# A change to a kernel

A Trainium2 kernel in Tile. Each change is traced through the code before it is run; then its result is given, and at the end why.

## The inputs

From the reference program:

~~~python
D_MODEL = 1024
BATCH = 1
SEQ = 512
DEPTH = 2
DEC_BATCH = 1
DEC_SEQ = 32
PAST_LEN = 512
CHUNK = 64
N_MEM = 256
MEM_HEADS = 4
MEM_HEAD_DIM = D_MODEL // MEM_HEADS
D_FF = 2816
LRU_WIDTH = D_MODEL // 2
LRU_BLOCKS = 8
LRU_BLOCK = LRU_WIDTH // LRU_BLOCKS
CONV_WIDTH = 4
LRU_C = 8.0
RET_HEADS = 4
RET_WIDTH = D_MODEL // 2
RET_HEAD_DIM = RET_WIDTH // RET_HEADS
ROPE_BASE = 10000.0
L0_IN = 2 * LRU_WIDTH + 4 * RET_WIDTH
RWKV_HEAD = 64
RWKV_HEADS = D_MODEL // RWKV_HEAD
LORA_W = 64
LORA_A = 64
LORA_G = 128
LN_EPS = 1e-5
RWKV_GN_EPS = 64e-5
ALPHA = (2 * DEPTH) ** 0.25
BETA = (8 * DEPTH) ** -0.25
kernel_name = "hybrid_streaming_encoder_step"
~~~

The reference program's inputs, by name, type and shape:

~~~text
x_prompt: float32 [1, 512, 1024]
x_sample: float32 [1, 32, 1024]
mem_prompt: float32 [1, 256, 1024]
state_conv0: float32 [1, 3, 512]
state_lru0: float32 [1, 512]
state_ret0: float32 [1, 4, 128, 128]
state_shift1: float32 [1, 1, 1024]
state_wkv1: float32 [1, 16, 64, 64]
cache_mem_k: float32 [2, 1, 256, 4, 256]
cache_mem_v: float32 [2, 1, 256, 4, 256]
ln_g: float32 [2, 4, 1024]
ln_b: float32 [2, 4, 1024]
ffn_up: float32 [2, 2, 1024, 5632]
ffn_down: float32 [2, 2, 2816, 1024]
xa_q: float32 [2, 1024, 1024]
xa_k: float32 [2, 1024, 1024]
xa_v: float32 [2, 1024, 1024]
xa_o: float32 [2, 1024, 1024]
l0_w_in: float32 [1024, 3072]
l0_conv_w: float32 [4, 512]
l0_conv_b: float32 [512]
l0_lru_wa: float32 [8, 64, 64]
l0_lru_ba: float32 [512]
l0_lru_wx: float32 [8, 64, 64]
l0_lru_bx: float32 [512]
l0_lru_lambda: float32 [512]
l0_ret_gn_g: float32 [512]
l0_ret_gn_b: float32 [512]
l0_w_out: float32 [1024, 1024]
l1_mu: float32 [6, 1024]
l1_w_rkv: float32 [3, 1024, 1024]
l1_w0: float32 [1024]
l1_w1: float32 [1024, 64]
l1_w2: float32 [64, 1024]
l1_a0: float32 [1024]
l1_a1: float32 [1024, 64]
l1_a2: float32 [64, 1024]
l1_g1: float32 [1024, 128]
l1_g2: float32 [128, 1024]
l1_k_k: float32 [1024]
l1_k_a: float32 [1024]
l1_r_k: float32 [16, 64]
l1_gn_g: float32 [1024]
l1_gn_b: float32 [1024]
l1_w_out: float32 [1024, 1024]
~~~

## The kernel

This version passes the check below. Parts that the changes do not touch are left out, as marked.

~~~python
import math
from bisect import bisect_right, insort
from contextlib import contextmanager
import numpy as np
import concourse.bass as bass
import concourse.tile as tile
from concourse import mybir
from concourse.hw_specs import get_activation_tables
F32 = mybir.dt.float32
F32R = mybir.dt.float32r
I32 = mybir.dt.int32
AF = mybir.ActivationFunctionType
ALU = mybir.AluOpType
PSUM = bass.MemoryType.PSUM
# ... lines 15 to 28 left out
PE = 42
# ... lines 30 to 46 left out
def const_arrays():
    c = {}
    c["ident"] = np.eye(128, dtype=np.float32)
# ... lines 50 to 59 left out
    mk = np.where(df >= 0, np.exp(lg[:, None, None] * np.maximum(df, 0.0)), 0.0) * sc
    c["rmask"] = np.ascontiguousarray(mk.transpose(1, 0, 2), np.float32)
# ... lines 62 to 70 left out
    c["bones"] = bo
    c["cent"] = (np.eye(128) - bo / 64).astype(np.float32)
    s = np.arange(32)[:, None]
    t = np.arange(32)[None, :]
    m = np.zeros((128, 64), np.float32)
    m[64:96, :32] = t >= s
# ... lines 77 to 82 stand in the diff
    inv = np.stack([-1 * ((k > r) & same(8)), -1 * ((k < r) & same(8)), (k > r) & same(16) & ~same(8), (k > r) & ~same(16), r == k],
                   1).astype(np.float32)
    c["winv"] = np.tile(inv, (4, 1, 1))
    sg = np.ones((128, 1), np.float32)
    sg[32:64] = sg[96:] = -1.0
    c["sgn"] = sg
    return c
class Event:
    def __init__(self):
        self.set, self.at = False, 0.0
    def __call__(self):
        return self.set
    def fire(self, K):
        self.set, self.at = True, K.end
class Res:
    def __init__(self, K, items):
        self.K, self.free = K, [(0.0, k, t) for k, t in enumerate(items)]
        self.n = len(self.free)
    def take(self, n=1):
        while True:
            yield lambda: len(self.free) >= n
            self.free.sort(key=lambda t: t[:2])
            t = self.free[n - 1][0]
            if t <= self.K.now:
                got = [self.pop() for _ in range(n)]
                return got if n > 1 else got[0]
            yield t
    def ready(self):
        return len(self.free) > 0 and min(t[0] for t in self.free) <= self.K.now
    def pop(self, k=0):
        return self.free.pop(k)[2]
    def give(self, *items):
        for t in items:
            self.n += 1
            self.free.append((self.K.end, self.n, t))
# ... lines 118 to 141 left out
class Clock:
    def __init__(self):
        self.lines = {k: (Line(), Line()) for k in ("pe", "v", "a", "g", "hw", "dma")}
        self.cells, self.queues = {}, {}
        self.runs = {k: [] for k in self.lines}
        self.now = self.end = self.last = self.pe_end = 0.0
        self.set = None
    def area(self, ap):
        t = ap.tensor
        if ap.space == DRAM:
            q, f = slice(0, 1), slice(0, 1)
            size = 1
        else:
            (ps, pn), rest = ap.ap[0], ap.ap[1:]
            p0, f0 = divmod(ap.offset, ps)
            size = ps // 32 + 1
            q = slice(p0 // 32, (p0 + pn - 1) // 32 + 1)
            f = slice(f0 // 32, (f0 + sum((n - 1) * st for st, n in rest)) // 32 + 1)
        c = self.cells.get(t.name)
        if c is None:
            c = self.cells[t.name] = np.zeros((2, 4, size))
# ... lines 163 to 173 left out
        if old is not None and old.tensor.name in self.cells:
            c = self.area(new)[0]
            c[1] = self.cells.pop(old.tensor.name).max()
    def op(self, eng, dur, outs, ins, band=0, queue=None):
# ... lines 178 to 184 left out
        lo, hi = self.lines[eng]
        if queue is not None:
# ... lines 187 to 189 left out
            e = lo.put(s + 1000.0, dur) + dur + 900.0
        elif band < 0:
# ... lines 192 to 196 left out
            lo.put(s, dur)
            e = s + dur
        else:
            s = lo.put(t, dur)
# ... lines 201 to 217 left out
class Arena:
    def __init__(self, t, size):
        self.t, self.spans, self.used = t, [(0, size)], {}
# ... lines 221 to 226 left out
        done = []
# ... lines 228 to 241 left out
    def top(self, n):
        e = self.t.shape[1]
# ... lines 244 to 260 left out
    def take(self, *shapes):
        sizes = [int(np.prod(s)) for s in shapes]
        box = []
        def cond():
            if box:
                return True
            got = self.try_take(sizes)
            if got is None:
                return False
            box.extend(got)
            return True
        yield cond
        return self.view(box, shapes)
    def view(self, box, shapes):
        aps = []
        for a, s in zip(box, shapes):
# ... lines 277 to 279 left out
            elif len(s) == 3:
                v = v.rearrange("p (a b c) -> p a b c", a=s[0], b=s[1])
            elif len(s) == 4:
# ... lines 283 to 288 left out
    def take(self, *shapes):
        box = []
        def cond():
            for a in self.parts:
                if not box:
                    got = a.try_take([int(np.prod(s)) for s in shapes])
                    if got is not None:
                        box.append((a, got))
            return bool(box)
        yield cond
        a, got = box[0]
        return a.view(got, shapes)
# ... lines 301 to 309 left out
def free_size(ap):
    n = 1
    for s in ap.shape[1:]:
# ... lines 313 to 316 left out
class Kern(Clock):
# ... lines 318 to 321 left out
        self.tasks = []
        self.uid = self.turn = self.band = 0
        self.tags = {}
    def plan(self, eng, dur, outs, ins, queue=None):
        s = self.op(eng, dur, outs, [t for t in ins if t is not None and not isinstance(t, (int, float))], self.band, queue)
# ... lines 327 to 336 stand in the diff
        k = in_.shape[0]
        self.plan("pe", 109.0, [out], [in_])
        self.nc.tensor.transpose(out, in_, self.ident[k0:k0 + k, k0:k0 + k])
    def _v(self, out, ins, fast=False):
        fast = fast and all(t.space != PSUM for t in ins)
        self.plan("v", 147 + free_size(out) / (1.92 if fast else 0.96), [out], ins)
    def tt(self, out, a, b, op=ALU.mult):
        self._v(out, [a, b])
        self.nc.vector.tensor_tensor(out, a, b, op=op)
    def gtt(self, out, a, b, op=ALU.mult):
        self.plan("g", 190 + free_size(out) * 2.1, [out], [a, b])
        self.nc.gpsimd.tensor_tensor(out, a, b, op=op)
    def ett(self, out, a, b, op=ALU.mult, lag=0.0):
        t = self.now
        for ap in (a, b):
            c, q, f = self.area(ap)
            t = max(t, c[0, q, f].max())
        n = free_size(out)
        dv, dg = 147 + n / 0.96, 190 + n * 2.1
        (lv, hv), (lg, hg) = self.lines["v"], self.lines["g"]
        if self.band < 0:
            lv, lg = hv, hg
        if lg.peek(t, dg) + dg + lag < lv.peek(t, dv) + dv:
            self.gtt(out, a, b, op)
        else:
            self.tt(out, a, b, op)
# ... lines 363 to 371 left out
    def vcopy(self, out, a):
        self._v(out, [a], True)
        self.nc.vector.tensor_copy(out, a)
# ... lines 375 to 380 left out
    def scan(self, out, a, b, ini):
        self.plan("v", 195 + free_size(out) * 2.0, [out], [a, b])
        self.nc.vector.tensor_tensor_scan(out, a, b, ini, op0=ALU.mult, op1=ALU.add)
    def rmax(self, out, a):
        self._v(a, [a])
        self.nc.vector.reduce_max(out, a, axis=mybir.AxisListType.X)
# ... lines 387 to 394 left out
    def act(self, out, a, f=AF.Copy, bias=None, scale=1.0, accum=None):
        dur = (165 if a.space == PSUM else 204) + free_size(out) / 1.2
        dur += 88 * ((bias is not None and not isinstance(bias, float)) + (not isinstance(scale, float)))
        sets = TABLES.get(f)
        if sets and self.set not in sets:
            self.set = sets[0]
            dur += 1283
        self.plan("a", dur, [out] if accum is None else [out, accum], [a])
        kw = {}
        if accum is not None:
            kw["accum_out"] = accum
        if f == AF.Copy and (bias is not None or not isinstance(scale, float)):
            f = AF.Identity
        if bias is None:
            bias = 0.0
        return self.nc.scalar.activation(out, a, f, bias=bias, scale=scale, **kw)
    def dma(self, out, a, queue="sync"):
        n = 4 * int(np.prod(out.shape))
# ... lines 413 to 418 left out
    def sigmoid(self, out, a, bias=None, half=None):
        self.act(out, a, AF.Tanh, bias=half, scale=0.5)
        self.ts(out, out, 0.5, 0.5, op0=ALU.mult, op1=ALU.add)
    def done(self):
        return self.end
# ... lines 424 to 428 left out
    def run(self):
        while self.tasks:
# ... lines 431 to 458 left out
            try:
# ... lines 460 to 462 left out
                elif callable(y):
# ... lines 464 to 466 left out
            except StopIteration:
                t[5].fire(self)
# ... lines 469 to 472 left out
    def setup_weights(self):
        self.slots = Res(self, [self.wslot(k) for k in range(NSLOT)])
        self.raws = Res(self, [self.pool.tile([128, 8, 128], F32, name="wr%d" % k) for k in range(NRAW)])
# ... lines 476 to 482 left out
    def wslot(self, k):
        t = self.slot("W%d" % k, [128, 2, 8, 128], F32R)
        return t[:, 0], t[:, 1], k
    def stream(self, granules, after=(), limit=None, first=0):
# ... lines 487 to 520 left out
    def _split(self, s):
# ... lines 522 to 533 left out
        self.ett(wl[:, :kc, :m], r[:, :kc, :m], wh[:, :kc, :m].bitcast(F32), ALU.subtract, GSP)
# ... lines 535 to 549 left out
    def linear(self, hf, xh, xl, kc=8, m=128):
# ... lines 551 to 553 left out
        ps = yield from self.mmb.take()
        out = ps[:m, :hf.n]
        for c in range(kc):
            self.mm(out, w[0][:, c, :m], xh[:, c], start=c == 0, stop=False)
            self.mm(out, w[1][:, c, :m], xh[:, c], start=False, stop=False)
        for c in range(kc):
            self.mm(out, w[0][:, c, :m], xl[:, c], start=False, stop=c == kc - 1)
        self.release(s, k)
        return ps
    def slot(self, tag, shape, dt=F32):
        self.uid += 1
        t = self.pool.tile(shape, dt, tag=tag, name="%s_%d" % (tag, self.uid))
        self.renew(self.tags.get(tag), t)
        self.tags[tag] = t
        return t
# ... lines 569 to 571 left out
def bc(ap, shape):
    return ap.to_broadcast(shape)
def build(tc, ins, outs, consts, stages=None):
    nc = tc.nc
    K = Kern(tc, ins, outs, consts, stages)
    with tc.tile_pool(name="sb", bufs=1) as pool, tc.tile_pool(name="ps", bufs=1, space=PSUM) as psp, \
            tc.tile_pool(name="dr", bufs=1, space=DRAM) as drp:
        K.pool, K.psp, K.drp = pool, psp, drp
        K.mmb = Res(K, [psp.tile([128, 512], F32, name="mm%d" % k) for k in range(4)])
        K.aux = Res(K, [psp.tile([128, 512], F32, name="ax%d" % k) for k in range(4)])
        K.setup_weights()
        K.ar = Arenas([Arena(pool.tile([128, n], F32, name="arena%d" % k), n) for k, n in enumerate(WORK)])
        K.ar2 = Arenas(K.ar.parts[1:])
# ... lines 585 to 587 left out
def load_params(K):
    nc, i = K.nc, K.i
    yield event(K, "x", "B")
    K.bones = K.pool.tile([128, 128], F32, name="bonest")
    K.dma(K.bones, K.c["bones"])
    K.cent = K.pool.tile([128, 128], F32, name="centt")
# ... lines 594 to 596 left out
    one = [("mu", i["l1_mu"].rearrange("i (r p) -> (i r) p", p=128), 48)]
    for n in ("w0", "a0", "k_k", "k_a", "gn_g", "gn_b"):
        one.append((n, i["l1_" + n].rearrange("(r p) -> r p", p=128), 8))
    one.append(("r_k", i["l1_r_k"].rearrange("(r a) b -> r (a b)", a=2), 8))
    groups.append(one)
    two = [("conv_w", i["l0_conv_w"].rearrange("j (r p) -> (j r) p", p=128), 16)]
# ... lines 603 to 609 left out
    K.pv = K.pool.tile([128, tot], F32, name="pv")
    col = 0
    for g in groups:
# ... lines 613 to 615 left out
        for n, ap, k in g:
            K.dma(st[r:r + k], ap)
            VEC[n] = col + r
            r += k
        ps = yield from K.aux.take()
        K.tr(ps[:, :r], st[:r])
        K.vcopy(K.pv[:, col:col + r], ps[:, :r])
        K.aux.give(ps)
        blk.free()
        col += r
    K.lng2 = K.pool.tile([128, 64], F32, name="lng2")
    K.ts(K.lng2, K.pv[:, VEC["ln_g"]:VEC["ln_g"] + 64], -0.5)
    K.gng2 = K.pool.tile([128, 8], F32, name="gng2")
    K.ts(K.gng2, vec(K, "gn_g", 0, 8), -4.0)
def vec(K, n, a, k=1):
    c = VEC[n] + a
    return K.pv[:, c:c + k]
def setup_consts(K):
    nc, pool, c = K.nc, K.pool, K.c
    K.ident = pool.tile([128, 128], F32, name="identt")
    K.dma(K.ident, c["ident"])
    K.ones = pool.tile([128, 128], F32, name="onest")
    K.memset(K.ones, 1.0 / D)
    K.eps = pool.tile([128, 4], F32, name="epst")
    K.memset(K.eps[:, 0:1], EPS)
    K.memset(K.eps[:, 1:2], 64 * GN_EPS)
def program(K):
    setup_consts(K)
    A, B = Half("A", NA, 0), Half("B", NB, NA)
    K.A, K.B = A, B
    i = K.i
    gran = []
    def add(ap, m0, m1, k0, k1):
        for m in range(m0, m1, 128):
            gran.append((ap[k0:k1, m:m + 128], (k1 - k0) // 128, 128))
    def ffn(l, e):
        up, dn = i["ffn_up"][l, e], i["ffn_down"][l, e]
        for j0, j1 in PIECES:
            for j in range(j0, j1):
                add(up, j * 128, j * 128 + 128, 0, D)
                add(up, FF + j * 128, FF + j * 128 + 128, 0, D)
            add(dn, 0, D, j0 * 128, j1 * 128)
    def sq(ap):
        add(ap, 0, D, 0, D)
    st = K.stages
    at = {}
    for name in st:
        at[name] = [len(gran)]
# ... lines 664 to 666 left out
        elif name[:3] == "mix" and l == 0:
# ... lines 668 to 679 left out
    K.go = False
    streams(K, gran, at)
    K.ev = {}
    K.params = K.spawn(load_params(K))
    K.ov = K.pool.tile([128, 48], F32, name="ov")
    K.memset(K.ov, 0.0)
    K.mix0 = []
    K.qt, K.fetch = Res(K, ["Q0", "Q1", "P0", "P1"]), Res(K, [0, 1, 2])
# ... lines 688 to 690 left out
        K.mix0 = [event(K, "mix0", "A"), event(K, "mix0", "B")]
    if "mix1" in st:
        K.spawn(setup_mix1(K))
    K.keys, K.vals = Res(K, []), Res(K, [])
    if not any(x[:2] == "xa" for x in st):
        give_kv(K, "VA", "VB")
    K.memkv = K.spawn(mem_kv(K), 9) if any(x[:2] == "xa" for x in st) else None
# ... lines 698 to 703 left out
    for first, ahead, last, more in SOLO:
# ... lines 705 to 748 left out
def split(K, hi, lo, src, k=0):
# ... lines 750 to 754 left out
def load_x(K, h):
# ... lines 756 to 764 left out
    for src, t0, m, st in parts:
        K.dma(st[:m], src)
    K.go = True
    yield
    for src, t0, m, st in parts:
        for q in range(2):
            ps = yield from K.aux.take()
            p3 = ps.rearrange("p (a b) -> p a b", a=4)
# ... lines 773 to 787 left out
    for dst, t0, m in parts:
# ... lines 789 to 791 left out
        for (dst, t0, m), blk in zip(parts, blks):
# ... lines 793 to 810 left out
    ps = yield from K.aux.take()
# ... lines 812 to 851 left out
def out_piece(K, h, j, ps, first=True, last=True):
    if last and j >= PUSH:
        K.task[7] = K.band = -1
# ... lines 855 to 867 left out
    elif j in (1, 5):
# ... lines 869 to 877 left out
        K.act(cm, out, scale=2.0)
# ... lines 879 to 896 left out
def rsqrt2(K, out, v, tmp, eps=None):
    if eps is None:
        K.act(tmp, v, AF.Ln)
    else:
        K.act(tmp, v, AF.Ln, bias=K.eps[:, eps:eps + 1])
    K.act(out, tmp, AF.Exp, scale=-0.5)
    K.tt(tmp, out, out)
    if eps is None:
        K.tt(tmp, tmp, v)
    else:
        K.stt(tmp, v, (EPS, 64 * GN_EPS)[eps], tmp, ALU.add, ALU.mult)
    K.stt(out, tmp, -3.0, out, ALU.add, ALU.mult)
def post_ln(K, h, l, e, whole=False, final=False):
    n, x = h.n, h.x
    col = (l * 4 + e) * 8
    yield K.params
    K.task[7] = -1
    yield K.done()
    bank = yield from K.aux.take()
    bank2 = None if 2 * n <= 512 else (yield from K.mmb.take())
    pm, ps = bank[:, :n], bank[:, n:2 * n] if bank2 is None else bank2[:, :n]
# ... lines 918 to 955 left out
    K.task[7] = 0
    yield d
def mem_kv(K):
# ... lines 959 to 971 left out
    ps = K.mmb.pop()
    K.kt = [K.drp.tile([1024, 256], F32, name="kt%d" % l) for l in range(2)]
    K.vt = [K.drp.tile([256, 1024], F32, name="vt%d" % l) for l in range(2)]
    blk = yield from K.ar.take((1024,))
    st, = blk
    for t in range(2):
        K.dma(st, i["mem_prompt"][0, t * 128:t * 128 + 128])
        p3 = ps.rearrange("p (a b) -> p a b", a=4)
        for q in range(2):
            for c in range(4):
                K.tr(p3[:, c], st[:, (q * 4 + c) * 128:(q * 4 + c) * 128 + 128])
            hi, lo = mh[:, q * 4:q * 4 + 4, t * 128:t * 128 + 128], ml[:, q * 4:q * 4 + 4, t * 128:t * 128 + 128]
# ... lines 984 to 989 left out
    for g, ap in enumerate(gran):
# ... lines 991 to 1007 left out
        p3 = ps[:, 256:].rearrange("p (a b) -> p a b", a=2)
# ... lines 1009 to 1031 left out
    for hd in range(4):
# ... lines 1033 to 1057 left out
        ps = yield from K.linear(h, hh, hl)
        yield from out_piece(K, h, j, ps)
        yield
def attend(K, h, l, hd, q, hh, hl, c0, m, qe, fin):
# ... lines 1062 to 1078 left out
    else:
        ps = yield from K.aux.take()
        p3 = ps.rearrange("p (c n) -> p c n", c=2)
# ... lines 1082 to 1092 left out
    ps = yield from K.aux.take()
# ... lines 1094 to 1118 left out
    ps = yield from K.aux.take()
    p3 = ps.rearrange("p (c n) -> p c n", c=2)
# ... lines 1121 to 1123 left out
    hi, lo = q[:, 0, :, c0:c0 + m], q[:, 1, :, c0:c0 + m]
# ... lines 1125 to 1129 left out
    ps = yield from K.aux.take()
    p3 = ps.rearrange("p (c n) -> p c n", c=2)
# ... lines 1132 to 1136 left out
    hi, lo = hh[:, 2 * hd:2 * hd + 2, c0:c0 + m], hl[:, 2 * hd:2 * hd + 2, c0:c0 + m]
# ... lines 1138 to 1143 left out
def setup_mix0(K):
# ... lines 1145 to 1147 left out
    K.rot = lc[:, 0:1088].rearrange("p (a b) -> p a b", a=2)
    K.rmask = lc[:, 1088:1600].rearrange("p (a b) -> p a b", a=4)
    K.rxi = lc[:, 1600:2112].rearrange("p (a b) -> p a b", a=4)
    K.rzeta = lc[:, 2112:2120]
    K.ret = lc[:, 2120:2632].rearrange("p (a b) -> p a b", a=4)
    K.bd = K.slot("Q0", [128, 2, 4, 128])
    K.ar0 = Arenas([Arena(K.slot(t, [128, 1152]), 1152) for t in ("Q1", "P0", "P1")])
# ... lines 1155 to 1163 left out
    K.tail = K.pool.tile([128, 4, 3], F32, name="tail")
    K.hlast = K.pool.tile([128, 4], F32, name="hlast")
    hb = K.pool.tile([128, 8], F32, name="hb")
    K.ts(hb, vec(K, "lru_ba", 0, 8), 0.5)
    K.hba, K.hbx = hb[:, 0:4], hb[:, 4:8]
# ... lines 1169 to 1172 left out
    ab, u, z, z2, acc, K.nc8 = (q[:, k] for k in range(6))
    K.ts(ab, lam, -1.0)
    K.tt(ab, ab, lam, ALU.max)
    K.act(u, ab, AF.Exp, scale=-1.0)
    K.ts(z, u, 2.0, op0=ALU.add)
# ... lines 1178 to 1180 left out
    K.ts(acc, z2, 1.0 / 19, 1.0 / 17, op0=ALU.mult, op1=ALU.add)
    for k in (15, 13, 11, 9, 7, 5, 3, 1):
        K.tt(acc, acc, z2)
        K.ts(acc, acc, 1.0 / k, op0=ALU.add)
    K.tt(acc, acc, z)
    K.ts(ab, lam, -1.0, 0.0, op0=ALU.mult, op1=ALU.max)
    K.stt(acc, acc, 2.0, ab, ALU.mult, ALU.add)
    K.ts(K.nc8, acc, 8.0)
    K.c8 = K.pool.tile([128, 4], F32, name="c8")
# ... lines 1190 to 1193 left out
    K.qt.give("Q0", "Q1", "P0", "P1")
def event(K, *key):
    return K.ev.setdefault(key, Event())
def mixer0(K, h):
    nc, n = K.nc, h.n
    hh = K.slot("HH" + h.name, [128, 8, n], F32R)
    hl = K.slot("HL" + h.name, [128, 8, n], F32R)
# ... lines 1201 to 1203 left out
    for t in W_IN:
        kind, j = divmod(t, 4)
# ... lines 1206 to 1208 left out
        elif kind in (1, 5):
            blk = yield from K.ar.take((n,))
        elif kind in (2, 3):
# ... lines 1212 to 1214 left out
        ps = yield from K.linear(h, h.xh, h.xl)
        if kind == 0:
            cb = blk.aps[0]
            K.act(cb[:, 3:259], ps[:, :256])
            if isb:
                yield event(K, "tail", j)
                K.vcopy(cb[:, 0:3], K.tail[:, j])
                c0 = VEC["conv0"] + j
                K.vcopy(cb[:, 259:262], K.pv[:, c0:c0 + 9:4])
                K.act(cb[:, 262:294], ps[:, 256:288])
                K.vcopy(K.ov[:, j:j + 9:4], cb[:, 256:259])
                K.vcopy(K.ov[:, 12 + j:12 + j + 9:4], cb[:, 291:294])
                event(K, "tail", "B", j).fire(K)
            else:
                K.memset(cb[:, 0:3], 0.0)
                K.vcopy(K.tail[:, j], cb[:, 256:259])
                event(K, "tail", j).fire(K)
            evs.append(K.spawn(lru(K, h, j, blk, gel, hh, hl)))
        elif kind == 1:
            K.act(blk.aps[0], ps[:, :n], AF.Gelu_apprx_tanh)
            gel[j] = blk
        elif kind == 5:
            K.act(blk.aps[0], ps[:, :n], AF.Tanh, scale=0.5)
            K.stt(blk.aps[0], blk.aps[0], 1.0, ps[:, :n], ALU.add, ALU.mult)
            sil[j] = blk
        elif kind in (2, 3):
# ... lines 1241 to 1245 left out
            K.gtt(sw, sw, sn)
            K.gtt(a, a, sw, ALU.add)
# ... lines 1248 to 1255 left out
    event(K, "mix0", h.name).fire(K)
    yield K.done()
    for j in range(8):
        ps = yield from K.linear(h, hh, hl)
        yield from out_piece(K, h, j, ps)
        yield
def lru(K, h, j, blk, gel, hh, hl):
# ... lines 1263 to 1268 left out
    cw = lambda k: vec(K, "conv_w", k * 4 + j)
    K.act(xc, cb[:, 0:w], AF.Identity, bias=vec(K, "conv_b", j), scale=cw(0))
    for k in (1, 2, 3):
        K.stt(xc, cb[:, k:k + w], cw(k), xc, ALU.mult, ALU.add)
    yield K.done()
    pr, pi = yield from K.aux.take(2)
    K.mm(pr[:, :w], K.bd[:, 0, j], xc)
    K.mm(pi[:, :w], K.bd[:, 1, j], xc)
# ... lines 1277 to 1280 left out
    K.act(t, r, AF.Tanh, scale=K.nc8[:, j:j + 1])
    K.act(r, r, AF.Exp, scale=K.c8[:, j:j + 1])
    K.gtt(xc, xc, g)
    K.tt(g, r, r)
    K.stt(t, g, 1.0, t, ALU.add, ALU.mult)
# ... lines 1286 to 1291 left out
    if isb:
        parts.append((259, 32, vec(K, "lru0", j)))
    for a, m, ini in parts:
        K.scan(g[:, a:a + m], r[:, a:a + m], xc[:, a:a + m], ini)
    if isb:
        K.vcopy(K.ov[:, 24 + j:25 + j], g[:, 255:256])
        K.vcopy(K.ov[:, 28 + j:29 + j], g[:, 290:291])
        event(K, "h", "B", j).fire(K)
    else:
        K.vcopy(K.hlast[:, j:j + 1], g[:, 255:256])
        event(K, "h", j).fire(K)
# ... lines 1303 to 1310 left out
def rsqrt_small(K, out, v, tmp, eps):
    K.ts(v, v, eps, op0=ALU.add)
    K.ts(tmp.bitcast(I32), v.bitcast(I32), 1, op0=ALU.logical_shift_right)
    K.ts(out.bitcast(I32), tmp.bitcast(I32), -1.0, float(0x5f3759df), op0=ALU.mult, op1=ALU.add)
    for _ in range(3):
        K.tt(tmp, out, out)
        K.tt(tmp, tmp, v)
        K.ts(tmp, tmp, -0.5, 1.5, op0=ALU.mult, op1=ALU.add)
        K.tt(out, out, tmp)
def retain(K, h, hd, qb, kb, vb, sil, hh, hl):
# ... lines 1321 to 1323 left out
    k, tmp = kb
    v, = vb
    chunks = [(0, 128), (128, 128)] + ([(256, 32)] if isb else [])
    blk = yield from K.ar0.take((128,), (128,), (128,), (len(chunks), 128), (48,))
    m, vt, kt, o, st = blk
    yield K.done()
    xi = K.rxi[:, hd]
    for t0, L in chunks:
        K.gtt(qx[:, t0:t0 + L], q[:, t0:t0 + L], xi[:, :L])
    s2 = None
    if isb:
        yield event(K, "ret", hd)
# ... lines 1336 to 1338 left out
        K.dma(s2, K.i["state_ret0"][0, hd])
    for ci, (t0, L) in enumerate(chunks):
        zero = not isb and ci == 0
        S = s2 if L == 32 else K.ret[:, hd]
        p1 = yield from K.aux.take()
        K.mm(p1[:L, 0:L], k[:, t0:t0 + L], q[:, t0:t0 + L])
        K.tr(p1[:L, 128:256], v[:, t0:t0 + L])
        K.tr(p1[:L, 256:384], k[:, t0:t0 + L])
        K.tt(m[:L, :L], p1[:L, 0:L], K.rmask[:L, hd, :L])
        K.act(vt[:L], p1[:L, 128:256])
        zc = hd + (4 if L == 32 else 0)
        K.act(kt[:L], p1[:L, 256:384], AF.Identity, scale=K.rzeta[:L, zc:zc + 1])
        K.aux.give(p1)
        yield K.done()
        p2 = yield from K.aux.take()
        K.mm(p2[:L, 0:128], m[:L, :L], vt[:L], stop=zero)
        if not zero:
            K.mm(p2[:L, 0:128], qx[:, t0:t0 + L], S, start=False)
        K.mm(p2[:, 128:256], kt[:L], vt[:L])
        K.act(o[:L, ci], p2[:L, 0:128])
        if zero:
            K.vcopy(S, p2[:, 128:256])
        else:
            K.stt(S, S, float(np.exp(LOG_G[hd].astype(np.float64) * L)), p2[:, 128:256], ALU.mult, ALU.add)
        K.aux.give(p2)
        K.bn(st[:L, 18 + ci * 2:20 + ci * 2], st[:L, ci * 6:ci * 6 + 6], o[:L, ci])
        yield K.done()
    if isb:
        K.gdma(K.o["p_ret"][0, hd], K.ret[:, hd])
        K.gdma(K.o["s_ret"][0, hd], s2)
    else:
        event(K, "ret", hd).fire(K)
    groups = [(128, 0, 2)] + ([(32, 2, 1)] if isb else [])
    for L, c0, c in groups:
        rsqrt_small(K, st[:L, 24 + c0:24 + c0 + c], st[:L, 19 + 2 * c0:20 + 2 * (c0 + c - 1):2], st[:L, 30 + c0:30 + c0 + c], EPS)
    pt = yield from K.aux.take()
    for ci, (t0, L) in enumerate(chunks):
        K.ts(o[:L, ci], o[:L, ci], st[:L, 18 + ci * 2:19 + ci * 2], st[:L, 24 + ci:25 + ci], op0=ALU.subtract, op1=ALU.mult)
    yield K.done()
    for ci, (t0, L) in enumerate(chunks):
        K.tr(pt[:, t0:t0 + L], o[:L, ci])
    K.act(tmp, pt[:, :n], AF.Identity, bias=vec(K, "ret_gn_b", hd), scale=vec(K, "ret_gn_g", hd))
    K.aux.give(pt)
    K.gtt(tmp, tmp, sil[hd].aps[0])
    split(K, hh[:, 4 + hd], hl[:, 4 + hd], tmp)
    for b in (blk, qb, kb, vb, sil[hd]):
# ... lines 1385 to 1388 left out
def setup_mix1(K):
# ... lines 1390 to 1392 left out
    lc = K.slot("LC", [128, 2888])
    K.w2a2, K.g2, K.smask = lc[:, 0:1024], lc[:, 1024:2048], lc[:, 2048:2560]
    K.winv = lc[:, 2560:2720].rearrange("p (k t) -> p k t", k=5)
    K.wmask, K.sgn = lc[:, 2816:2880], lc[:, 2880:2881]
# ... lines 1397 to 1401 left out
    K.dma(K.wmask, c["wmask"])
    K.dma(K.winv, c["winv"])
    K.dma(K.sgn, c["sgn"])
    K.xlast = K.pool.tile([128, 8], F32, name="xlast")
    event(K, "lc1").fire(K)
def lora_weights(K, h):
    yield K.params
    if h is K.A:
        yield lambda: len(K.qt.free) == 4 and len(K.keys.free) == 2 and len(K.vals.free) == 2
        for res in (K.qt, K.keys, K.vals):
            res.free.clear()
        event(K, "l1").fire(K)
    yield event(K, "l1")
    wa, wm, g1, gm = h.l1 = [t[:, a:a + 1024].rearrange("p (c m) -> p c m", c=8)
                             for t in (K.slot(u + h.name, [128, 8 * h.n]) for u in ("HL", "V")) for a in (0, 1024)]
    for t, u, nm, p in ((g1, gm, "l1_g1", 5), (wa[:, :, 0:64], wm[:, :, 0:64], "l1_w1", 3),
# ... lines 1418 to 1420 left out
        K.gtt(u, t, vec(K, "mu", p * 8, 8)[:, :, None].to_broadcast(list(t.shape)))
    event(K, "l1w", h.name).fire(K)
def mixer1(K, h):
# ... lines 1424 to 1428 left out
    dx = K.slot("HH" + h.name, [128, 8, n])
    K.tt(dx[:, :, 1:256], x[:, :, 0:255], x[:, :, 1:256], ALU.subtract)
    if isb:
# ... lines 1432 to 1434 left out
        K.tt(dx[:, :, 256], vec(K, "shift1", 0, 8), x[:, :, 256], ALU.subtract)
        K.vcopy(K.ov[:, 32:40], x[:, :, 255])
        K.vcopy(K.ov[:, 40:48], x[:, :, 287])
        event(K, "shift", "B").fire(K)
    else:
        K.ts(dx[:, :, 0], x[:, :, 0], -1.0)
        K.vcopy(K.xlast, x[:, :, 255])
        event(K, "xlast").fire(K)
    yield
    mu = lambda p, c: vec(K, "mu", p * 8 + c)
    wa, wm, g1, gm = h.l1
    h.tw, h.tg = K.slot("SUM" + h.name, [128, n]), K.slot("TG" + h.name, [128, n])
    for u, v in ((wa, wm), (g1, gm)):
        ps = yield from K.aux.take()
        for c in range(8):
            K.mm(ps[:, :n], u[:, c], x[:, c], start=c == 0, stop=False)
            K.mm(ps[:, :n], v[:, c], dx[:, c], start=False, stop=c == 7)
# ... lines 1452 to 1459 left out
    for p in (2, 1, 0):
        blk = yield from K.ar2.take((2, n))
        for c in range(8):
            xm = blk.aps[0][:, c % 2]
            K.stt(xm, dx[:, c], mu(p, c), x[:, c], ALU.mult, ALU.add)
# ... lines 1465 to 1469 left out
        dst[p] = K.slot({2: "V", 1: "HL", 0: "HH"}[p] + h.name, [128, 8, n])
# ... lines 1471 to 1476 left out
    event(K, "proj", h.name).fire(K)
# ... lines 1478 to 1484 left out
    yh = K.slot("HH" + h.name, [128, 8, n], F32R)
    yl = K.slot("XL" + h.name, [128, 8, n], F32R)
# ... lines 1487 to 1489 left out
        ps = yield from K.linear(h, yh, yl)
        yield from out_piece(K, h, j, ps)
        yield
    h.xh = K.slot("XH" + h.name, [128, 8, n], F32R)
    h.xl = K.slot("XL" + h.name, [128, 8, n], F32R)
def wkv_norm(K, w):
    for b, (h, t0, L) in enumerate(w.blk):
        yield event(K, "chain", b)
        F = 8 * L
        o = h.k[:, :, t0:t0 + L]
        v, q = (w.nb[:, k:k + F].rearrange("p (a b) -> p a b", a=8) for k in (0, 512))
        bv = lambda t: t[:, :, None].to_broadcast([128, 8, L])
        yield K.done()
        ps = yield from w.pl.take()
# ... lines 1504 to 1521 stand in the diff
            K.mm(ps[:, j * L:j * L + L], K.g2[:, j * 128:j * 128 + 128], h.tg[:, t0:t0 + L])
        K.tt(o, o, ps[:, :F].rearrange("p (a b) -> p a b", a=8))
        w.pl.give(ps)
        if b in (3, 8):
            event(K, "wkv", h.name).fire(K)
        yield
def wkv(K):
    nc = K.nc
    A, B = K.A, K.B
    w = K.w = type("W", (), {})()
# ... lines 1532 to 1541 stand in the diff
    w.z2 = [nt[:, 0:512], nt[:, 512:1024]]
    w.tb = [tb[:, 1536:1792], tb[:, 1792:2048], None]
    w.y = [K.slot("Q0", [128, 16, 64]), raws[0].rearrange("p a (b v) -> p (a b) v", v=64)]
# ... lines 1545 to 1551 stand in the diff
    w.nb, w.tb[2] = nb.aps[0][:, :1024], nb.aps[0][:, 1024:]
    w.a = [ar.t[:, top + 512 * k:top + 512 * k + 512] for k in range(5)]
    w.rs = ar.t[:, top + 2560:top + 2816].rearrange("p (g v) -> p g v", g=4)
    a3 = yield from K.aux.take(3)
    m2 = yield from K.mmb.take(2)
    w.cb, w.pl, w.pb = a3[:2], Res(K, a3[2:]), Res(K, m2)
    w.ps = w.pb
# ... lines 1559 to 1563 left out
    nb.free()
    K.qt.give("Q0", "P1")
    give_kv(K, "VB")
    K.aux.give(*a3)
    K.mmb.give(*m2)
    K.raws.give(*raws)
# ... lines 1570 to 1578 stand in the diff
def wkv_prep(K, w):
    nc = K.nc
    for b, (h, t0, L) in enumerate(w.blk):
        nch = L // 32
        yield event(K, "proj", h.name)
        F = 8 * L
        r, k, v = (t[:, :, t0:t0 + L] for t in (h.r, h.k, h.v))
# ... lines 1586 to 1592 stand in the diff
        K.ts(flat(a5), pn[:, :F], 1e-24, op0=ALU.max)
        w.pb.give(pn)
        rsqrt2(K, a3, a5, a1)
        K.stt(a4, a4, -0.5, a3, ALU.mult, ALU.mult)
        for q, t, nm in ((0, a1, "w0"), (64, a3, "a0")):
            ps = yield from w.pb.take()
            for j in range(8):
                K.mm(ps[:, j * L:j * L + L], K.w2a2[q:q + 64, j * 128:j * 128 + 128], h.tw[q:q + 64, t0:t0 + L])
            K.tt(t, ps[:, :F].rearrange("p (a b) -> p a b", a=8), vb(nm), ALU.add)
            w.pb.give(ps)
            K.act(t, t, AF.Exp, scale=-1.0)
            K.act(t, t, AF.Ln, bias=1.0)
            K.act(t, t, AF.Exp, scale=-1.0)
        yield
        K.scan(flat(a2), K.smask[:, :F], flat(a1), 0.0)
        K.act(a1, a2, AF.Exp, scale=-DEC)
        K.act(a2, a2, AF.Exp, scale=DEC)
# ... lines 1610 to 1649 stand in the diff
        w.pb.give(pn)
def wkv_solve(K, w):
    nc = K.nc
    for b, (h, t0, L) in enumerate(w.blk):
        nch = L // 32
        n = 128 * nch
        yield event(K, "kb", b)
        yield lambda: b < 3 or event(K, "chain", b - 3).set
        view = lambda t: t.rearrange("p (g t) -> p g t", t=32)
        cut = lambda t: view(t[:, :n])
        m = lambda k: K.winv[:, k:k + 1].to_broadcast([128, 4 * nch, 32])
        et, ft, d, dt, idt, id2, gt, id4, iw, iw2 = (cut(w.z[k]) for k in (0, 1, 2, 3, 4, 5, 2, 3, 5, 2))
        d2, t8, t16 = (w.z2[k].rearrange("p (s n) -> p s n", s=2)[:, :, :n].rearrange("p s (g t) -> p s g t", t=32)
                       for k in (0, 1, 0))
        def product(out, left, right):
            for g in range(4 * nch):
                for q in range(4):
                    u = slice(32 * q, 32 * q + 32)
                    K.mm(out[u, g], left[u, g], right[u, g], side=4)
# ... lines 1669 to 1691 stand in the diff
        product(pt, d, dt)
        both = ps.rearrange("p (s n) -> p s n", s=2)[:, :, :n].rearrange("p s (g t) -> p s g t", t=32)
        K.act(d2, both)
        K.tt(id2, p, m(4), ALU.add)
        w.ps.give(ps)
        yield
        ps, p, pt = yield from bank()
        product(p, d2[:, 1], d2[:, 0])
        product(pt, id2, idt)
        K.tt(id4, p, m(4), ALU.add)
# ... lines 1702 to 1704 left out
        ps, p, pt = yield from bank()
        product(p, gt, id4)
        product(pt, id4, gt)
        both = ps.rearrange("p (s n) -> p s n", s=2)[:, :, :n].rearrange("p s (g t) -> p s g t", t=32)
# ... lines 1709 to 1711 left out
        ps, p, pt = yield from bank()
        product(p, et, t8[:, 0])
# ... lines 1714 to 1716 left out
        ps, p, pt = yield from bank()
        product(p, t8[:, 1], iw)
        product(pt, iw, t8[:, 1])
        both = ps.rearrange("p (s n) -> p s n", s=2)[:, :, :n].rearrange("p s (g t) -> p s g t", t=32)
        K.act(t16, both)
        w.ps.give(ps)
        yield
        ps, p, pt = yield from bank()
# ... lines 1725 to 1730 stand in the diff
        K.act(cut(w.tb[b % 3]), p)
        w.ps.give(ps)
        event(K, "prep", b).fire(K)
        yield
def wkv_load(K, w):
    for ci, (b, c) in enumerate(w.chunks):
# ... lines 1737 to 1752 stand in the diff
            for j in range(4):
                K.tr(ps[0:32, j * 128:j * 128 + 128], h.v[:, 4 * q + j, t0 + 32 * c:t0 + 32 * c + 32])
            K.act(Y[64:96, 8 * q:8 * q + 8], ps[0:32].rearrange("p (g v) -> p g v", g=8))
            w.pl.give(ps)
            yield
        event(K, "load", ci).fire(K)
def state_out(K, w, Y, dst):
    blk = yield from K.ar.take((16, 64))
    st, = blk
    for q in range(2):
        ps = yield from w.pl.take()
        for g in range(8):
            K.tr(ps[0:64, g * 64:g * 64 + 64], Y[0:64, 8 * q + g])
        K.act(st[0:64, 8 * q:8 * q + 8], ps[0:64].rearrange("p (g k) -> p g k", g=8))
        w.pl.give(ps)
# ... lines 1768 to 1770 left out
def wkv_chain(K, w):
    nc = K.nc
    K.gmemset(w.y[0][0:64], 0.0)
    b0, b1 = w.cb
    pr, pu = b0[:, :256], b0[:, 256:]
    RS = w.rs
    for ci, (b, c) in enumerate(w.chunks):
        h, t0, L = w.blk[b]
        Y, Yn, TB = w.y[ci % 2], w.y[(ci + 1) % 2], w.tb[b % 3].rearrange("p (g t) -> p g t", t=32)
        if L == 32:
# ... lines 1781 to 1783 left out
            K.dma(st[0:64], K.i["state_wkv1"][0].rearrange("h v k -> v h k"))
            yield K.done()
            for q in range(2):
                for g in range(8):
                    K.tr(b1[0:64, g * 64:g * 64 + 64], st[0:64, 8 * q + g])
                K.act(Y[0:64, 8 * q:8 * q + 8], b1[0:64].rearrange("p (g k) -> p g k", g=8))
# ... lines 1790 to 1796 stand in the diff
        K.act(RS, pr.rearrange("p (g v) -> p g v", g=4))
        yield event(K, "prep", b)
        yield K.done()
        for g in range(4):
            for q in range(4):
                u = slice(32 * q, 32 * q + 32)
                K.mm(pu[u, g * 64:g * 64 + 64], TB[u, 4 * c + g], RS[u, g], side=4)
        yg = Y.rearrange("p (g q) v -> p q g v", q=4)
        for q in range(4):
            f = K.vcopy if q % 4 == 3 else K.act
            f(yg[96:128, q], pu[32 * q:32 * q + 32].rearrange("p (g v) -> p g v", g=4))
# ... lines 1808 to 1819 stand in the diff
            K.mm(pr[64 * e:64 * e + 64, j * 32:j * 32 + 32], Y[:, hd], X[:, hd, 0:32], side=2)
# ... lines 1821 to 1833 stand in the diff
                yield from state_out(K, w, Yn, K.o["s_wkv"][0])
        yield t
def place_tables(nc):
    sets = get_activation_tables(nc.arch)
    common = set.intersection(*sets.values())
    for bb in [b.bb for b in nc.bb_map.values()]:
        ins = bb.instructions
        use = [(k, i.func) for k, i in enumerate(ins) if type(i).__name__ == "InstActivation" and i.func not in common]
# ... lines 1842 to 1856 left out
        out, at = [], 0
# ... lines 1858 to 1865 left out
        bb.instructions = out + ins[at:]
# ... lines 1867 to 1876 left out
def kernel(**inputs):
# ... lines 1878 to 1881 left out
    for name in INS:
        a = np.ascontiguousarray(inputs[name])
        arrays["in_" + name] = a
        ins[name] = nc.dram_tensor("in_" + name, a.shape, mybir.dt.from_np(a.dtype), kind="ExternalInput").ap()
    for name, a in const_arrays().items():
        arrays["in_c_" + name] = a
        consts[name] = nc.dram_tensor("in_c_" + name, a.shape, mybir.dt.from_np(a.dtype), kind="ExternalInput").ap()
    for name, shape in OUTS:
        outs[name] = nc.dram_tensor("out_" + name, shape, F32, kind="ExternalOutput").ap()
# ... lines 1891 to 1895 left out
~~~

## The check

Each version is built for the chip and then run in the instruction-level simulator with its race detector on. The run must end, and the outputs must be finite and agree with the reference within bounds. A version can fail by a data race, a semaphore race, a deadlock, NaN or inf, wrong values, a read of memory that it has not written, or a refusal by the build. The simulator fills memory that was never written with NaN and refuses most reads of bytes that still belong to an earlier tile. Tile gives a tile its slot at its first write; tiles of one tag take their slots in the order in which the code first writes them, while other ready work may be reordered; a deadlock over slots is found when the kernel is built.

## Change 1, to the kernel above

~~~diff
--- before.py
+++ after.py
@@ -77,6 +77,7 @@
     m[64:96, 32:] = t > s
     m[96:, :32] = -(t >= s).astype(np.float32)
     m[96:, 32:] = t > s
+    m[:64] = m[64:]
     c["wmask"] = m
     r, k = np.arange(32)[:, None], np.arange(32)[None, :]
     same = lambda n: r // n == k // n
@@ -327,10 +328,13 @@
         self.tc.cur_priority = 10000000 + int(s) + self.band * (BAND if self.band > 0 else 0000)
     def mm(self, out, lhsT, rhs, start=True, stop=True, side=1):
         n = free_size(rhs)
+        m = out.shape[0]
         if lhsT.dtype == F32R:
-            cost = n / 2.4 + 13 if n >= 256 else max(4 * n / 2.4, 108.0) + 2
+            cost = n / 2.4 + 13 if n >= 256 else max(4 * n / 2.4, m / 1.2) + 2
+        elif m > 64 and side == 1:
+            cost = max(4 * n / 2.4, 2 * m / 1.2) + 15
         else:
-            cost = max(4 * n / 2.4, 108.0) / side + 2
+            cost = (4 * n / 2.4 + 2 * m / 1.2) / side + 2
         self.plan("pe", cost, [out], [lhsT, rhs])
         self.nc.tensor.matmul(out, lhsT, rhs, start=start, stop=stop)
     def tr(self, out, in_, k0=0):
@@ -1504,18 +1508,17 @@
         p3 = ps[:, :F].rearrange("p (a b) -> p a b", a=8)
         K.mm(p3, K.cent, o)
         K.act(v, p3, AF.Square)
-        K.act(o, p3)
+        yield K.done()
+        pv = yield from w.pb.take()
+        p4 = pv[:, :F].rearrange("p (a b) -> p a b", a=8)
+        K.mm(p4, K.bones, v)
+        rsqrt2(K, q, p4, v, 1)
+        w.pb.give(pv)
+        K.tt(o, p3, q)
         w.pl.give(ps)
-        yield K.done()
-        ps = yield from w.pl.take()
-        p3 = ps[:, :F].rearrange("p (a b) -> p a b", a=8)
-        K.mm(p3, K.bones, v)
-        rsqrt2(K, q, p3, v, 1)
-        w.pl.give(ps)
-        K.gtt(o, o, q)
-        K.gtt(o, o, bv(K.gng2))
-        K.gtt(o, o, h.r[:, :, t0:t0 + L], ALU.add)
-        K.gtt(o, o, bv(vec(K, "gn_b", 0, 8)), ALU.add)
+        K.tt(o, o, bv(K.gng2))
+        K.tt(o, o, h.r[:, :, t0:t0 + L], ALU.add)
+        K.tt(o, o, bv(vec(K, "gn_b", 0, 8)), ALU.add)
         yield
         ps = yield from w.pl.take()
         for j in range(8):
@@ -1532,10 +1535,15 @@
     slots, raws = yield from K.lend(3, 1)
     tags = ["W%d" % t[2] for t in slots]
     w.units = Res(K, [])
-    for t in ("XHA", "XLA", tags[0], tags[1]):
+    for t in ("XHA", "XLA"):
         units(K, w, t, 2048)
-    for t in ("Q1", "P0"):
-        units(K, w, t, 1152)
+    kl = K.slot(tags[0], [128, 2, 2, 8, 64])
+    w.kls = Res(K, [kl[:, 0], kl[:, 1]])
+    kt = K.slot(tags[1], [128, 2, 16, 64])
+    w.kt = [kt[:, 0], kt[:, 1]]
+    for t in w.kt:
+        K.vcopy(t[0:64], K.ident[0:64, None, 0:64].to_broadcast([64, 16, 64]))
+    K.qt.give("Q1", "P0")
     tb = K.slot(tags[2], [128, 2048])
     w.z = [tb[:, k:k + 256] for k in range(0, 1536, 256)]
     nt = K.slot("P1", [128, 1152])
@@ -1545,7 +1553,7 @@
     w.blk = [(A, 64 * b, 64) for b in range(4)] + [(B, 64 * b, 64) for b in range(4)] + [(B, 256, 32)]
     w.pc = Res(K, [K.pool.tile([64, 8, 2], F32, name="pc%d" % k) for k in range(6)])
     w.chunks = [(b, c) for b, (h, t0, L) in enumerate(w.blk) for c in range(L // 32)]
-    w.ck, w.gone = {}, ()
+    w.ck, w.kl, w.gone = {}, {}, ()
     ar = K.ar.parts[0]
     top = yield from ar.top(2816)
     nb = yield from K.ar2.take((1280,))
@@ -1570,9 +1578,9 @@
     K.slots.give(*[K.wslot(t[2]) for t in slots])
 def units(K, w, tag, size):
     t = K.slot(tag, [128, size])
-    w.units.give(*[(tag, t[:, a:a + 1024].rearrange("p (h t) -> p h t", h=16)) for a in range(0, size - 1023, 1024)])
+    w.units.give((tag, t[:, 0:2048].rearrange("p (c h t) -> p c h t", c=2, h=16)))
 def wkv_turn(K, w):
-    w.gone = ("XHA", "XLA", "Q1", "P0")
+    w.gone = ("XHA", "XLA")
     w.units.free = [u for u in w.units.free if u[2][0] not in w.gone]
     for t in ("XHB", "XLB"):
         units(K, w, t, 2304)
@@ -1586,7 +1594,7 @@
         a1, a2, a3, a4, a5 = (t[:, :F].rearrange("p (a b) -> p a b", a=8) for t in w.a)
         flat = lambda t: t.rearrange("p a b -> p (a b)")
         vb = lambda nm: vec(K, nm, 0, 8)[:, :, None].to_broadcast([128, 8, L])
-        K.gtt(a4, k, vb("k_k"))
+        K.tt(a4, k, vb("k_k"))
         K.act(a5, a4, AF.Square)
         pn = yield from w.pb.take()
         K.mm(pn[:, :F], K.bones, flat(a5))
@@ -1610,40 +1618,66 @@
         ic, P, Pv, kk = a3, a1, a2, a4
         K.stt(a5, ic, -1.0, vb("k_a"), ALU.add, ALU.mult)
         K.stt(k, a5, 1.0, k, ALU.add, ALU.mult)
-        K.ett(a3, kk, ic)
+        K.tt(a3, kk, ic)
         yield
         if b == 4:
             wkv_turn(K, w)
+        tx, X = yield from w.units.take()
+        KL = w.kl[b] = yield from w.kls.take()
+        by = lambda t: t.rearrange("p j (c t) -> p c j t", t=32)
+        kb = KL[:, :nch].rearrange("p c j (s t) -> p s c j t", s=2)
+        xv = X[:, :nch].rearrange("p c (j e) (s t) -> p e s c j t", e=2, s=2)
+        K.tt(kb[:, 0], by(k), by(Pv))
+        K.tt(kb[:, 1], by(a3), by(Pv))
+        K.tt(xv[:, 0, 0], by(r), by(P))
+        K.tt(xv[:, 0, 1, :, :, 1:32], by(kk)[:, :, :, 1:32], by(P)[:, :, :, 0:31])
+        K.vcopy(xv[:, 0, 1, :, :, 0], by(kk)[:, :, :, 0])
+        yield
+        yield lambda: b == 0 or event(K, "cut", b - 1).set
+        n = 128 * nch
+        cut = lambda t: t[:, :n].rearrange("p (g t) -> p g t", t=32)
+        mk = lambda i: K.winv[:, i:i + 1].to_broadcast([128, 4 * nch, 32])
+        ps = yield from w.pb.take()
+        up, lo = cut(ps[:, :256]), cut(ps[:, 256:])
+        for out, x, y in ((up, KL, X), (lo, X, KL)):
+            for c in range(nch):
+                for hd in range(16):
+                    j, e = divmod(hd, 2)
+                    g, q = divmod(hd, 4)
+                    u = slice(64 * e, 64 * e + 64)
+                    x1, y1 = (t[u, c, j if t is KL else 2 * j, 32:64] for t in (x, y))
+                    K.mm(out[32 * q:32 * q + 32, 4 * c + g], x1, y1, side=4)
+        et, ft, d, dt = (cut(w.z[i]) for i in range(4))
+        K.tt(dt, up, mk(0))
+        K.tt(d, lo, mk(1))
+        K.tt(et, up, mk(2))
+        K.tt(ft, up, mk(3))
+        w.pb.give(ps)
+        event(K, "kb", b).fire(K)
+        yield
         for c in range(nch):
-            (tx, X), (tk, KL) = yield from w.units.take(2)
             PC = yield from w.pc.take()
-            w.ck[b, c] = (X, KL, PC, tx, tk)
-            kb = KL.rearrange("p (j e) (s t) -> p e s j t", e=2, s=2)
-            xv = X.rearrange("p (j e) (s t) -> p e s j t", e=2, s=2)
-            u = slice(32 * c, 32 * c + 32)
+            w.ck[b, c] = (X[:, c], KL[:, c], PC, tx, X)
             for e in range(2):
-                q = slice(e * 64, e * 64 + 64)
-                f = K.tt if e else K.ett
-                f(kb[0:64, e, 0], k[q, :, u], Pv[q, :, u])
-                f(kb[0:64, e, 1], a3[q, :, u], Pv[q, :, u])
-                f(xv[0:64, e, 0], r[q, :, u], P[q, :, u])
-                f(xv[0:64, e, 1, :, 1:32], kk[q, :, 32 * c + 1:32 * c + 32], P[q, :, 32 * c:32 * c + 31])
-                K.vcopy(xv[0:64, e, 1, :, 0], kk[q, :, 32 * c])
-                K.vcopy(PC[:, :, e], P[q, :, 32 * c + 31])
-                yield
-            for q in range(2):
-                ps = yield from w.pb.take()
-                for g in range(8):
-                    hd = 8 * q + g
-                    K.mm(ps[64:128, g * 64:g * 64 + 64], KL[0:64, hd], X[0:64, hd])
-                K.tt(X[64:128, 8 * q:8 * q + 8], ps[64:128].rearrange("p (g t) -> p g t", g=8),
-                     K.wmask[64:128, None, :].to_broadcast([64, 8, 64]))
-                w.pb.give(ps)
+                K.vcopy(PC[:, :, e], P[64 * e:64 * e + 64, :, 32 * c + 31])
+            ps = yield from w.pb.take()
+            for j in range(8):
+                for e in range(2):
+                    p, col = 64 * (j % 2), ((j // 2) * 2 + e) * 64
+                    u = slice(64 * e, 64 * e + 64)
+                    K.mm(ps[p:p + 64, col:col + 64], KL[u, c, j], X[u, c, 2 * j], side=4)
+            x2 = X[:, c].rearrange("p (j e) t -> p e j t", e=2)
+            K.act(x2[0:64, 1], x2[64:128, 0])
+            x4 = X[:, c].rearrange("p (a p2 e) t -> p p2 a e t", p2=2, e=2)
+            for p in range(2):
+                u = slice(64 * p, 64 * p + 64)
+                K.tt(x4[64:128, p], ps[u].rearrange("p (a e t) -> p a e t", a=4, e=2),
+                     K.wmask[u, None, None, :].to_broadcast([64, 4, 2, 64]))
+            w.pb.give(ps)
             event(K, "kl", b, c).fire(K)
             yield
-        event(K, "kb", b).fire(K)
-        K.ett(a2, r, k)
-        K.ett(a2, a2, vb("r_k"))
+        K.tt(a2, r, k)
+        K.tt(a2, a2, vb("r_k"))
         pn = yield from w.pb.take()
         K.mm(pn[:, :F], K.bones, flat(a2))
         K.tt(r, pn[:, :F].rearrange("p (a b) -> p a b", a=8), v)
@@ -1669,23 +1703,7 @@
         def bank():
             ps = yield from w.ps.take()
             return ps, cut(ps[:, :256]), cut(ps[:, 256:])
-        ps, up, lo = yield from bank()
-        for c in range(nch):
-            X, KL = w.ck[b, c][:2]
-            for hd in range(16):
-                g, q = divmod(hd, 4)
-                u = slice(32 * q, 32 * q + 32)
-                K.mm(up[u, 4 * c + g], KL[0:64, hd, 32:64], X[0:64, hd, 32:64], side=4)
-            for hd in range(16):
-                g, q = divmod(hd, 4)
-                u = slice(32 * q, 32 * q + 32)
-                K.mm(lo[u, 4 * c + g], X[0:64, hd, 32:64], KL[0:64, hd, 32:64], side=4)
-        K.tt(dt, up, m(0))
-        K.tt(d, lo, m(1))
-        K.tt(et, up, m(2))
-        K.tt(ft, up, m(3))
-        w.ps.give(ps)
-        K.gtt(idt, dt, m(4), ALU.add)
+        K.tt(idt, dt, m(4), ALU.add)
         yield
         ps, p, pt = yield from bank()
         product(p, dt, d)
@@ -1725,6 +1743,7 @@
         product(p, ft, t16[:, 0])
         K.tt(iw2, m(4), p, ALU.subtract)
         w.ps.give(ps)
+        event(K, "cut", b).fire(K)
         yield
         ps, p, pt = yield from bank()
         product(p, iw2, t16[:, 1])
@@ -1737,16 +1756,17 @@
         h, t0, L = w.blk[b]
         yield event(K, "kl", b, c)
         KL = w.ck[b, c][1]
-        ps = yield from w.pl.take()
-        flat = KL.rearrange("p h t -> p (h t)")
-        for g in range(8):
-            K.tr(ps[:, g * 64:g * 64 + 64], flat[0:64, g * 128:g * 128 + 128])
+        yield lambda: ci < 2 or event(K, "done", ci - 2).set
+        KT = w.kt[ci % 2]
         for q in range(2):
-            u = slice(64 * q, 64 * q + 64)
-            K.act(KL[64:128, q::2], ps[u].rearrange("p (g v) -> p g v", g=8), AF.Identity, scale=K.sgn[u])
-        w.pl.give(ps)
-        yield
-        yield lambda: ci < 2 or event(K, "done", ci - 2).set
+            ps = yield from w.pl.take()
+            for g in range(4):
+                K.tr(ps[0:64, g * 128:g * 128 + 128], KL[:, 4 * q + g])
+            K.act(KT[64:128, 8 * q:8 * q + 8], ps[0:64].rearrange("p (g v) -> p g v", g=8), AF.Identity, scale=K.sgn[0:64])
+            w.pl.give(ps)
+            yield
+        if c == L // 32 - 1:
+            w.kls.give(w.kl[b])
         Y = w.y[ci % 2]
         for q in range(2):
             ps = yield from w.pl.take()
@@ -1790,7 +1810,8 @@
             blk.free()
         yield event(K, "load", ci)
         yield K.done()
-        X, KL, PC, tx, tk = w.ck[b, c]
+        X, KL, PC, tx, pair = w.ck[b, c]
+        KT = w.kt[ci % 2]
         for hd in range(16):
             g, q = divmod(hd, 4)
             K.mm(pr[32 * q:32 * q + 32, g * 64:g * 64 + 64], X[0:96, hd, 32:64], Y[0:96, hd], side=4)
@@ -1808,12 +1829,12 @@
         yield K.done()
         for k in range(16):
             g, q = divmod(k, 2)
-            K.mm(b1[64 * q:64 * q + 64, g * 64:g * 64 + 64], KL[64:128, 8 * q + g], Y[64:128, 8 * q + g], side=2)
+            K.mm(b1[64 * q:64 * q + 64, g * 64:g * 64 + 64], KT[:, 8 * q + g], Y[:, 8 * q + g], side=2)
         pc = PC.rearrange("p j e -> p (j e)")
         for q in range(2):
             yn = Yn[0:64, 8 * q:8 * q + 8]
-            K.tt(yn, b1[64 * q:64 * q + 64].rearrange("p (g v) -> p g v", g=8), Y[0:64, 8 * q:8 * q + 8], ALU.add)
-            K.tt(yn, yn, pc[:, 8 * q:8 * q + 8, None].to_broadcast([64, 8, 64]))
+            K.tt(yn, b1[64 * q:64 * q + 64].rearrange("p (g v) -> p g v", g=8),
+                 pc[:, 8 * q:8 * q + 8, None].to_broadcast([64, 8, 64]))
         t = K.done()
         for hd in range(16):
             j, e = divmod(hd, 2)
@@ -1821,13 +1842,10 @@
         K.act(h.k[:, :, t0 + 32 * c:t0 + 32 * c + 32], pr.rearrange("p (j t) -> p j t", j=8))
         event(K, "done", ci).fire(K)
         w.pc.give(PC)
-        for u in ((tx, X), (tk, KL)):
-            if u[0] not in w.gone:
-                w.units.give(u)
         if c == L // 32 - 1:
+            if tx not in w.gone:
+                w.units.give((tx, pair))
             event(K, "chain", b).fire(K)
-            if b == 3:
-                K.qt.give("Q1", "P0")
             if b == 7:
                 yield from state_out(K, w, Yn, K.o["p_wkv"][0])
             if b == 8:
~~~

### Trace

1. The hunks, in order.
 - `wmask`: rows 0:64 get a copy of rows 64:128.
 - `mm`: the planning cost only.
 - `wkv_norm`: the centred value stays in the `w.pl` bank, a `w.pb` bank holds the variance, and four `gtt` become `tt`.
 - `wkv` setup: units only on `XHA` and `XLA`; `kl` on `tags[0]`, `kt` on `tags[1]`; `Q1` and `P0` given back early; `w.kl` added.
 - `units`/`wkv_turn`: one unit is [128, 2, 16, 64].
 - `wkv_prep`: new X and KL layouts, the `up`/`lo` products moved here from `wkv_solve`, and a wait on `cut`.
 - `wkv_solve`: the first stage removed, event `cut` added.
 - `wkv_load`: transposes KL into `kt`.
 - `wkv_chain`: 128-row state product, units returned per block.

2. Norm. Does holding `w.pl` while taking `w.pb` make a cycle? The printed holders of `w.pb` in prep and solve never ask for `w.pl` before giving it back, so there is none. `K.tt(o, p3, q)` has one PSUM and one SBUF input, which is legal. `rsqrt2` leaves -2 times the inverse root of a sum of 64 squares. `gng2` is -4 times the gain, so the product is 8 times the gain, as before.

3. Sizes. `XHA` is 8 x 256 = 2048 columns, and one unit takes 0:2048. `XHB` is 8 x 288 = 2304 and also takes 0:2048. `kl` is 2 x 2 x 8 x 64 = 2048 and `kt` is 2 x 16 x 64 = 2048, each equal to a weight slot. `give((tag, view))` stores one pair, and `tx, X = yield from w.units.take()` unpacks it. No new space is used.

4. Units and KL over time. Blocks 0 and 1 take both units; block 2 waits for chain 0. At b=4 the turn brings `XHB` and `XLB`; blocks 2 and 3 are not returned, because `tx not in w.gone` is false. KL: block 2 waits until `w.kls.give(w.kl[b])` at the last chunk of block 0, after its transposes are emitted. Loading chunk ci needs `done` of ci-2, which needs only earlier blocks. No cycle appears.

5. X contents. `xv[:, 0, ...]` puts head 2j on partitions 0:64 and head 2j+1 on 64:128, both in slot 2j. The inter-chunk products read those. Then `K.act(x2[0:64, 1], x2[64:128, 0])` moves the odd head down before `K.tt(x4[64:128, p], ...)` overwrites rows 64:128. In block 8, nch=1 and only chunk 0 is written and read. For j=3, e=1: p=64 and col=(1*2+1)*64=192. In the view a=1, p2=1, e=1, head 4+2+1=7=2j+e, which agrees. The mask on rows 0:64 is the copied one, loaded by the `wmask` DMA.

6. `kt`. `K.tr(ps[0:64, g*128:...], KL[:, 4*q + g])` yields columns (e, key), so the eight heads are 8q+2g+e. `sgn[0:64]` is +1 then -1, as before. The `kt` rows 0:64 are the identity, so `K.mm(b1[...], KT[:, 8*q+g], Y[:, 8*q+g])` gives the old state plus the update, then multiplied by `pc`. Rows 0:64 of Y hold the state and 64:128 hold v and u. Values and initialisation hold. Reuse of `kt[ci % 2]` waits on `done` of ci-2, fired after that product.

7. The `up`/`lo` matmuls: contraction rows are 64e:64e+64, output quadrant q = hd mod 4. Do two row tiles share a quadrant? For hd even, e=0 and q is 0 or 2; for hd odd, e=1 and q is 1 or 3. Each quadrant always sees the same row tile. The Trainium skill, on PSUM, puts the measured collision at bank x 32-partition quadrant, so this loop keeps clear of the measured case.

8. The chunk product is different:
 `p, col = 64 * (j % 2), ((j // 2) * 2 + e) * 64`
 `K.mm(ps[p:p + 64, col:col + 64], KL[u, c, j], X[u, c, 2 * j], side=4)`.
 First trips: j=0, e=0 reads rows 0:64 and writes partitions 0:64, columns 0:64. Then j=0, e=1 reads rows 64:128 and writes partitions 0:64, columns 64:128. Same bank, same quadrants 0 and 1, disjoint row groups. Middle trip j=3: both write partitions 64:128, columns 128:192 and 192:256. Last trip j=7: partitions 64:128, columns 384:448 and 448:512. Every e pair of every chunk repeats this.

9. Is anything between the two writes? Both are TensorE instructions on one tile, emitted with no yield, and a scheduler that keeps queue order for TensorE adds no wait. The TensorE page says matmuls on different row groups run concurrently, so queue order is no shield. At 64 fp32 columns this lies in the range where the error was measured.

10. Did the removed code have the same pattern? It used `KL[0:64, hd], X[0:64, hd]`, always rows 0:64. `product` pairs row tile q with quadrant q. The `w0`/`a0` pair uses rows 0:64 and 64:128 but takes a separate bank for each. Among the printed parts, the shared quadrant is new.

11. The `cut` event. Which bytes does it guard? Prep writes `et, ft, d, dt` as `w.z[0..3]`. In solve the indices are `(0, 1, 2, 3, 4, 5, 2, 3, 5, 2)`, so `iw2` is `w.z[2]`, the same bytes as `d`. `cut` fires after `K.tt(iw2, ...)`, then comes `yield`, then `product(p, iw2, t16[:, 1])`. If prep is resumed first, `iw2` of b-1 is overwritten in emission order and the inverse of that block is wrong. `w.pb` has two banks, so a free one may be at hand.

12. Which task resumes first is in the left-out lines of `run`. Prep of b is also held by `units` until chain b-2, and at b=1 by a long front of vector work, so it may arrive after the product. This fault is possible rather than certain.

13. The early `K.qt.give("Q1", "P0")`: these tags now have no unit on them, and the end returns only `Q0` and `P1`, so the count stays four.

14. Weighing. The row-tile pairs of step 8 occur on every schedule from block 0 onward, before any value is compared. The `iw2` overwrite depends on task order and would give finite wrong values. What remains uncertain is whether the race check applies to two writes of TensorE itself. The forecast is an unordered PSUM bank conflict, with wrong values as the second possibility.

Verdict before the run: it fails with a data race (chance of passing: 42 in 100).

### Result

The version failed with a data race.

~~~text
PsumBankConflict: PSUM bank conflict (core 0): PE WRITE(mm1_64) and the earlier PE WRITE(mm1_64) both use PSUM bank 1, partitions 0-31, and nothing orders them: the earlier instruction is PE instruction #13836 and engine PE is only synchronized with PE instructions through #13765. PSUM collision: two Tensor Engine matmuls from different row tiles (stationary operands at SBUF partitions 0 and 64, tiling mode 64x64) write the same PSUM bank quadrant (partitions 0-63 and 0-63) without ordering. The PE array runs different row tiles of one tiling mode concurrently; on trn2 this is NRT error 1004 (PSUM_COLLISION) at 4 or more fp32 columns per matmul and silently wrong sums at 1-2 columns.
Prior Instruction I-17826 :  PE Matmult out=[dt.float32@mm1_64_set:[[512, 64], [1, 64]]] in=[dt.float32@XHA_108_17549_set:[[2048, 64], [1, 64]], dt.float32@W2_110_17551_set:[[2048, 64], [1, 64]]] start_tensor_calc=True stop_tensor_calc=True tile_size=(64, 64) tile_position=(0, 0) 
Current Instruction I-17827 :  PE Matmult out=[dt.float32@mm1_64_set+64:[[512, 64], [1, 64]]] in=[dt.float32@XHA_108_17549_set+131072:[[2048, 64], [1, 64]], dt.float32@W2_110_17551_set+131072:[[2048, 64], [1, 64]]] start_tensor_calc=True stop_tensor_calc=True tile_size=(64, 64) tile_position=(64, 0) 
~~~

## Trying a fix

Steps 8 and 9 found it: I-17826 and I-17827 are j=0, e=0 and e=1, row tiles 0 and 64 writing `mm1_64` columns 0:64 and 64:128 on partitions 0:64. Each row tile needs its own quadrants. Step 11's early `cut` is mended too.

~~~diff
--- before.py
+++ after.py
@@ -1664,14 +1664,12 @@
             for j in range(8):
                 for e in range(2):
-                    p, col = 64 * (j % 2), ((j // 2) * 2 + e) * 64
                     u = slice(64 * e, 64 * e + 64)
-                    K.mm(ps[p:p + 64, col:col + 64], KL[u, c, j], X[u, c, 2 * j], side=4)
+                    K.mm(ps[u, j * 64:j * 64 + 64], KL[u, c, j], X[u, c, 2 * j], side=4)
             x2 = X[:, c].rearrange("p (j e) t -> p e j t", e=2)
             K.act(x2[0:64, 1], x2[64:128, 0])
-            x4 = X[:, c].rearrange("p (a p2 e) t -> p p2 a e t", p2=2, e=2)
-            for p in range(2):
-                u = slice(64 * p, 64 * p + 64)
-                K.tt(x4[64:128, p], ps[u].rearrange("p (a e t) -> p a e t", a=4, e=2),
-                     K.wmask[u, None, None, :].to_broadcast([64, 4, 2, 64]))
+            for e in range(2):
+                u = slice(64 * e, 64 * e + 64)
+                K.tt(x2[64:128, e], ps[u].rearrange("p (j t) -> p j t", j=8),
+                     K.wmask[u, None, :].to_broadcast([64, 8, 64]))
             w.pb.give(ps)
             event(K, "kl", b, c).fire(K)
@@ -1744,8 +1742,8 @@
         K.tt(iw2, m(4), p, ALU.subtract)
         w.ps.give(ps)
-        event(K, "cut", b).fire(K)
         yield
         ps, p, pt = yield from bank()
         product(p, iw2, t16[:, 1])
+        event(K, "cut", b).fire(K)
         K.act(cut(w.tb[b % 3]), p)
         w.ps.give(ps)
~~~

Row tile 0 now writes only partitions 0:64 and row tile 64 only 64:128, with eight blocks of 64 columns filling the 512-column bank. The masked read uses the same head order, 2j+e. Firing `cut` after the last product on `iw2` protects `w.z[2]`; preparation waits for it holding no `w.pb` bank, so no cycle appears. A later fault hidden by the early stop, or the shifted schedule, remains the risk; passing is likely. Chance of passing: 82 in 100.

The patched version passed the check.

The run confirms both edits together; the patched version was not run on a chip. It cures the quadrant overlap. "Each row tile needs its own quadrants" is too strong: a separate bank, or a wait between the writes, would also do. The `cut` hunk was not run alone, so it is not proven; whether it was needed turns on the task order, which the left-out lines of `run` decide.

## Why change 1 failed

Before the change, contraction over `KL[0:64, hd]` kept one row tile. The guide quoted on that page forbids even a shared bank at one time. The patched loop still writes one bank from two row tiles, in different quadrants, as `product` does; the check accepts that, and the error measured on the page is for one quadrant of a bank. For the failing version the page and the message give error 1004 on a chip at this width (not run there).

The trace in hindsight. Steps 8 and 9 decided it; j=3 and j=7 recount correctly too.

Step 12 is false where it says "held by `units` until chain b-2". Blocks 0 and 1 take the first two units, and `wkv_turn` adds two fresh ones for blocks 4 and 5, so at b=1, 4 and 5 no chain releases the unit. The step also rested on left-out lines of `run`.

Step 4's "blocks 2 and 3 are not returned" depends on that unseen order; a unit returned before the turn is dropped by the filter in `wkv_turn`.

Step 5's "inter-chunk" is wrong: the `up`/`lo` products pair `X` and `KL` of one chunk `c`. Step 10's "a separate bank for each" is not assured either: `w.pb.give(ps)` runs before the next `take`, so the same bank may come back; the `K.tt` that reads it stands between the two row tiles.

Step 11's `iw2` overwrite recounts as possible, but no run showed it. The patched version lacks it: `cut` now fires after `product(p, iw2, t16[:, 1])`. Step 14's doubt about two TensorE writes is settled: they are checked.

To carry over. When matmuls read their contraction rows from different row tiles, list row tile against output bank and quadrant for each pair; two row tiles of one tiling mode on one quadrant of one bank need an ordering wait or an explicit drain between them, or else separate quadrants or banks, even at disjoint columns.
